# Feed-forward up-projection: pair 2 moved to the seven-product scheme, spare weight-buffer schedule adjusted, intermediate dumps for the first pairs

A Trainium2 kernel in Tile, reviewed for correctness before it was run.

## The reference

~~~python
import math
import jax, jax.numpy as jnp
from jax import lax
import numpy as np
D_MODEL = 1024
BATCH = 1
SEQ = 512
DEPTH = 1
N_MIXERS = 2
N_ATTN_LAYERS = (DEPTH + N_MIXERS - 1) // N_MIXERS
N_SSM_LAYERS = DEPTH // N_MIXERS
ATTN_HEAD_DIM = 64
ATTN_HEADS = D_MODEL // ATTN_HEAD_DIM
Q_BLOCK = 128
SSM_EXPAND = 2
SSM_D_INNER = SSM_EXPAND * D_MODEL
SSM_HEAD_DIM = 64
SSM_HEADS = SSM_D_INNER // SSM_HEAD_DIM
SSM_GROUPS = 8
SSM_STATE = 128
SSM_CONV = 4
SSM_CHUNK = 128
SSM_XBC = SSM_D_INNER + 2 * SSM_GROUPS * SSM_STATE
FFN_DIM = 2816
FFN_CONV = 3
PLE_DIM = 256
LN_EPS = 1e-5
RMS_EPS = 1e-5
DEEPNORM_ALPHA = (2 * DEPTH) ** 0.25
DEEPNORM_BETA = (8 * DEPTH) ** -0.25
kernel_name = "fox_ssd_interleaved_deepnorm_trunk"
def layer_norm(x, g, b):
    xf = x.astype(jnp.float32)
    mu = jnp.mean(xf, axis=-1, keepdims=True)
    var = jnp.mean(jnp.square(xf - mu), axis=-1, keepdims=True)
    return ((xf - mu) * lax.rsqrt(var + LN_EPS) * g + b).astype(x.dtype)
def causal_dwconv(u, w, b):
    K = w.shape[0]
    S = u.shape[1]
    up = jnp.pad(u, ((0, 0), (K - 1, 0), (0, 0)))
    out = b
    for k in range(K):
        out = out + up[:, k:k + S] * w[k]
    return out
def fox_mixer(x, w_in, b_f, w_out):
    Bsz, S, _ = x.shape
    H, Dh = ATTN_HEADS, ATTN_HEAD_DIM
    proj = x @ w_in
    q, k, v, f_logit = jnp.split(proj, [D_MODEL, 2 * D_MODEL, 3 * D_MODEL], axis=-1)
    q = q.reshape(Bsz, S, H, Dh).transpose(0, 2, 1, 3)
    k = k.reshape(Bsz, S, H, Dh).transpose(0, 2, 1, 3)
    v = v.reshape(Bsz, S, H, Dh).transpose(0, 2, 1, 3)
    log_f = jax.nn.log_sigmoid(f_logit.astype(jnp.float32) + b_f)
    c = jnp.cumsum(log_f, axis=1).transpose(0, 2, 1)
    nb = S // Q_BLOCK
    qb = q.reshape(Bsz, H, nb, Q_BLOCK, Dh).transpose(2, 0, 1, 3, 4)
    cqb = c.reshape(Bsz, H, nb, Q_BLOCK).transpose(2, 0, 1, 3)
    kpos = jnp.arange(S)
    scale = 1.0 / math.sqrt(Dh)
    def block(args):
        qi, cqi, bi = args
        s = jnp.einsum('bhqd,bhkd->bhqk', qi, k).astype(jnp.float32) * scale
        s = s + cqi[..., None] - c[:, :, None, :]
        qpos = bi * Q_BLOCK + jnp.arange(Q_BLOCK)
        s = jnp.where(kpos[None, :] <= qpos[:, None], s, -jnp.inf)
        pr = jax.nn.softmax(s, axis=-1)
        return jnp.einsum('bhqk,bhkd->bhqd', pr.astype(v.dtype), v)
    o = lax.map(block, (qb, cqb, jnp.arange(nb)))
    o = o.transpose(1, 0, 3, 2, 4).reshape(Bsz, S, D_MODEL)
    return o @ w_out
def ssd_scan(xh, dt, A, Bm, Cm):
    Bsz, S = xh.shape[0], xh.shape[1]
    G, R, P, N, Q = SSM_GROUPS, SSM_HEADS // SSM_GROUPS, SSM_HEAD_DIM, SSM_STATE, SSM_CHUNK
    nc = S // Q
    def to_chunks(t):
        return jnp.moveaxis(t.reshape((Bsz, nc, Q) + t.shape[2:]), 1, 0)
    xc = to_chunks(xh.reshape(Bsz, S, G, R, P))
    dtc = to_chunks(dt.reshape(Bsz, S, G, R))
    Bc = to_chunks(Bm)
    Cc = to_chunks(Cm)
    A_g = A.reshape(G, R)
    tri = jnp.tril(jnp.ones((Q, Q), dtype=bool))[None, :, :, None, None]
    def step(state, inp):
        x_, dt_, B_, C_ = inp
        acum = jnp.cumsum(dt_ * A_g, axis=1)
        seg = acum[:, :, None] - acum[:, None, :]
        L = jnp.exp(jnp.where(tri, seg, -jnp.inf))
        CB = jnp.einsum('btgn,bsgn->btsg', C_, B_)
        y_intra = jnp.einsum('btsg,btsgr,bsgr,bsgrp->btgrp', CB, L, dt_, x_)
        y_inter = jnp.einsum('btgn,bgrpn,btgr->btgrp', C_, state, jnp.exp(acum))
        w_end = jnp.exp(acum[:, -1:] - acum) * dt_
        new_state = state * jnp.exp(acum[:, -1])[..., None, None] + \
            jnp.einsum('bsgn,bsgr,bsgrp->bgrpn', B_, w_end, x_)
        return new_state, (y_intra + y_inter).astype(jnp.float32)
    state0 = jnp.zeros((Bsz, G, R, P, N), jnp.float32)
    _, y = lax.scan(step, state0, (xc, dtc, Bc, Cc))
    return jnp.moveaxis(y, 0, 1).reshape(Bsz, S, SSM_HEADS, P)
def ssd_mixer(x, w_in, conv_w, conv_b, dt_bias, A_log, D_skip, norm_w, w_out):
    Bsz, S, _ = x.shape
    GN = SSM_GROUPS * SSM_STATE
    proj = x @ w_in
    z, xBC, dt_raw = jnp.split(proj, [SSM_D_INNER, SSM_D_INNER + SSM_XBC], axis=-1)
    xBC = jax.nn.silu(causal_dwconv(xBC, conv_w, conv_b))
    xs, Bm, Cm = jnp.split(xBC, [SSM_D_INNER, SSM_D_INNER + GN], axis=-1)
    dt = jax.nn.softplus(dt_raw.astype(jnp.float32) + dt_bias)
    A = -jnp.exp(A_log.astype(jnp.float32))
    xh = xs.reshape(Bsz, S, SSM_HEADS, SSM_HEAD_DIM)
    y = ssd_scan(xh, dt, A,
                 Bm.reshape(Bsz, S, SSM_GROUPS, SSM_STATE),
                 Cm.reshape(Bsz, S, SSM_GROUPS, SSM_STATE))
    y = y + D_skip[:, None] * xh
    y = y.reshape(Bsz, S, SSM_D_INNER) * jax.nn.silu(z.astype(jnp.float32))
    yg = y.reshape(Bsz, S, SSM_GROUPS, SSM_D_INNER // SSM_GROUPS)
    yg = yg * lax.rsqrt(jnp.mean(jnp.square(yg), axis=-1, keepdims=True) + RMS_EPS)
    y = yg.reshape(Bsz, S, SSM_D_INNER) * norm_w
    return y.astype(x.dtype) @ w_out
def conv_ffn(x, w_up, conv_w, conv_b, w_down):
    u, g = jnp.split(x @ w_up, [FFN_DIM], axis=-1)
    g = causal_dwconv(g, conv_w, conv_b)
    return (jax.nn.gelu(g, approximate=False) * u) @ w_down
def setup_inputs(seed: int = 0) -> dict:
    key = jax.random.key(seed)
    ks = iter(jax.random.split(key, 40))
    def nrm(shape, scale):
        return jax.random.normal(next(ks), shape, jnp.float32) * scale
    D, H = D_MODEL, ATTN_HEADS
    NA, NB = N_ATTN_LAYERS, N_SSM_LAYERS
    beta = DEEPNORM_BETA
    x = nrm((BATCH, SEQ, D), 1.0)
    p = nrm((DEPTH, BATCH, SEQ, PLE_DIM), 1.0)
    attn_w_in = nrm((NA, D, 3 * D + H), D ** -0.5)
    attn_w_in = attn_w_in.at[:, :, 2 * D:3 * D].multiply(beta)
    attn_b_f = jax.random.uniform(next(ks), (NA, H), jnp.float32, 1.0, 6.0)
    attn_w_out = nrm((NA, D, D), beta * D ** -0.5)
    ssm_in_dim = 2 * SSM_D_INNER + 2 * SSM_GROUPS * SSM_STATE + SSM_HEADS
    ssm_w_in = nrm((NB, D, ssm_in_dim), D ** -0.5)
    ssm_conv_w = nrm((NB, SSM_CONV, SSM_XBC), SSM_CONV ** -0.5)
    ssm_conv_b = nrm((NB, SSM_XBC), 0.02)
    dt0 = jnp.exp(jax.random.uniform(next(ks), (NB, SSM_HEADS), jnp.float32,
                                     math.log(1e-3), math.log(1e-1)))
    ssm_dt_bias = dt0 + jnp.log(-jnp.expm1(-dt0))
    ssm_A_log = jnp.log(jax.random.uniform(next(ks), (NB, SSM_HEADS), jnp.float32, 1.0, 16.0))
    ssm_D = 1.0 + nrm((NB, SSM_HEADS), 0.1)
    ssm_norm_w = 1.0 + nrm((NB, SSM_D_INNER), 0.05)
    ssm_w_out = nrm((NB, SSM_D_INNER, D), beta * SSM_D_INNER ** -0.5)
    ln_mix_g = 1.0 + nrm((DEPTH, D), 0.05)
    ln_mix_b = nrm((DEPTH, D), 0.02)
    ffn_w_up = nrm((DEPTH, D, 2 * FFN_DIM), D ** -0.5)
    ffn_conv_w = nrm((DEPTH, FFN_CONV, FFN_DIM), FFN_CONV ** -0.5)
    ffn_conv_b = nrm((DEPTH, FFN_DIM), 0.02)
    ffn_w_down = nrm((DEPTH, FFN_DIM, D), beta * FFN_DIM ** -0.5)
    ln_ffn_g = 1.0 + nrm((DEPTH, D), 0.05)
    ln_ffn_b = nrm((DEPTH, D), 0.02)
    ple_w_proj = nrm((DEPTH, PLE_DIM, D), beta * PLE_DIM ** -0.5)
    ple_w_gate = nrm((DEPTH, D, D), D ** -0.5)
    ple_b_gate = nrm((DEPTH, D), 0.02)
    return {"x": x, "p": p,
            "attn_w_in": attn_w_in, "attn_b_f": attn_b_f, "attn_w_out": attn_w_out,
            "ssm_w_in": ssm_w_in, "ssm_conv_w": ssm_conv_w, "ssm_conv_b": ssm_conv_b,
            "ssm_dt_bias": ssm_dt_bias, "ssm_A_log": ssm_A_log, "ssm_D": ssm_D,
            "ssm_norm_w": ssm_norm_w, "ssm_w_out": ssm_w_out,
            "ln_mix_g": ln_mix_g, "ln_mix_b": ln_mix_b,
            "ffn_w_up": ffn_w_up, "ffn_conv_w": ffn_conv_w, "ffn_conv_b": ffn_conv_b,
            "ffn_w_down": ffn_w_down, "ln_ffn_g": ln_ffn_g, "ln_ffn_b": ln_ffn_b,
            "ple_w_proj": ple_w_proj, "ple_w_gate": ple_w_gate, "ple_b_gate": ple_b_gate}
def reference(x, p, attn_w_in, attn_b_f, attn_w_out, ssm_w_in, ssm_conv_w, ssm_conv_b,
              ssm_dt_bias, ssm_A_log, ssm_D, ssm_norm_w, ssm_w_out, ln_mix_g, ln_mix_b,
              ffn_w_up, ffn_conv_w, ffn_conv_b, ffn_w_down, ln_ffn_g, ln_ffn_b,
              ple_w_proj, ple_w_gate, ple_b_gate):
    for i in range(DEPTH):
        j = i // N_MIXERS
        if i % N_MIXERS == 0:
            mix = fox_mixer(x, attn_w_in[j], attn_b_f[j], attn_w_out[j])
        else:
            mix = ssd_mixer(x, ssm_w_in[j], ssm_conv_w[j], ssm_conv_b[j], ssm_dt_bias[j],
                            ssm_A_log[j], ssm_D[j], ssm_norm_w[j], ssm_w_out[j])
        x = layer_norm(DEEPNORM_ALPHA * x + mix, ln_mix_g[i], ln_mix_b[i])
        ffn = conv_ffn(x, ffn_w_up[i], ffn_conv_w[i], ffn_conv_b[i], ffn_w_down[i])
        x = layer_norm(DEEPNORM_ALPHA * x + ffn, ln_ffn_g[i], ln_ffn_b[i])
        gate = jax.nn.sigmoid(x @ ple_w_gate[i] + ple_b_gate[i])
        x = x + gate * (p[i] @ ple_w_proj[i])
    return x
_drawn_inputs = setup_inputs
def setup_inputs(seed=0):
    import zlib
    import numpy as np
    out = dict(_drawn_inputs(seed))
    spreads = {}
    factors = {'ln_mix_b': 2.848, 'ffn_conv_b': 8.0, 'ln_ffn_b': 3.073, 'ple_b_gate': 24.513}
    for name, (base, spread) in spreads.items():
        noise = np.random.default_rng([zlib.crc32(name.encode()), seed]).standard_normal(out[name].shape)
        drawn = base * np.exp(spread * noise) if base else spread * noise
        out[name] = __import__('jax').numpy.asarray(drawn.astype(out[name].dtype))
    for name, factor in factors.items():
        out[name] = (out[name] * factor).astype(out[name].dtype)
    return out
~~~

## The kernel before

This version passed the check below.

Parts that the change does not touch are left out, as marked.

~~~python
import itertools
import math
from contextlib import ExitStack
import concourse.bass as bass
import concourse.tile as tile
from concourse import mybir
from concourse._compat import with_exitstack
F32 = mybir.dt.float32
F32R = mybir.dt.float32r
BF16 = mybir.dt.bfloat16
AF = mybir.ActivationFunctionType
ALU = mybir.AluOpType
AX = mybir.AxisListType.X
P = 128
S = 512
D = 1024
H = 16
DH = 64
F = 2816
PLE = 256
NT = S // P
KD = D // P
NF = F // P
PAIRS = (range(0, 3), range(3, 6), range(6, 9))
REST = range(18, 22)
CHUNKS = (None,) + ((1,) * 8 + (0, 1, 2, 1),) * 2 + ((1, 1, 2, 1, 2, 2, 2, 1),)
UP_PAIRS = (1, 3, 4, 5, 6, 7, 8, 9)
KEPT = (1, 3, 4, 5, 6)
IN_DRAM = (7, 8)
BESIDE = {2: (0, 2, 3), 3: (0, 2, 3), 4: (0, 2, 3), 5: (0, 2), 6: (0, 2, 3), 7: (0, 2), 8: (0, 2, 3),
          9: (0, 2, 3), 10: (0, 2)}
DMA_PAIRS = (1, 2)
APART = (1, 3, 4, 5, 6, 7, 8, 9)
HALF = S // 2
ALPHA = 2.0 ** 0.25
EPS = 1e-5
SCALE = 1.0 / math.sqrt(DH)
NEG = -1.0e30
BIG = 3.0e38
UNIT = 1024
WARM = 14
V_HEADS = ((0, 7), (7, 5), (12, 4))
OUT_FIRST = {14: (0, 1), 15: (2, 3), 16: (4,), 17: (5, 6)}
RAW_BUFS = 4
COPIES = (2, 3)
COPIES_LATE = (5, 7, 9, 11)
BANKS = ("six", "six", "two", "six", "six", "six", "two", "six")
SPLIT_BUFS = 5
PT = ((0, 896, 512), (128, 512, 384), (256, 256, 256), (256, 0, 256))
PT_N = 1408
class Weights:
    def __init__(self, tc, pool):
        self.tc, self.nc, self.pool = tc, tc.nc, pool
        self.units, self.raw, self.parts = [], {}, {}
        self.loaded = self.cut = 0
        self.more, self.pieces = {}, {}
    def add(self, src, n=UNIT, inner=None, make=None, home=None, by_dma=False):
        self.units.append((src, n, inner, make, home, by_dma))
        return len(self.units) - 1
    def load_to(self, i):
        while self.loaded < min(i, len(self.units)):
            src, n, inner, make, _, _ = self.units[self.loaded]
            if self.loaded in self.more:
                t = self.more[self.loaded]()
            else:
                t = self.pool.tile([P, UNIT], F32, tag="raw", name=f"raw{self.loaded}", bufs=RAW_BUFS)
            c = 0
            for part, w, *queue in src if isinstance(src, list) else [(src, n)]:
                v = t[:, c:c + w]
                if len(part.shape) == 3:
                    v = v.rearrange("p (a b) -> p a b", b=part.shape[-1])
                (queue[0] if queue else self.nc.sync).dma_start(v, part)
                c += w
            if make is not None:
                make(None)
            self.raw[self.loaded] = t
            self.loaded += 1
    def make(self, i):
        if i < len(self.units) and i not in self.pieces and self.units[i][3] is not None:
            self.load_to(i + 1)
            self.pieces[i] = self.units[i][3](self.raw[i])
    def cut_to(self, i):
        while self.cut < min(i, len(self.units)):
            self.load_to(self.cut + 1)
            self.make(self.cut)
            self.make(self.cut + 1)
            src, n, inner, make, home, by_dma = self.units[self.cut]
            t = self.raw.pop(self.cut)
            behind = ExitStack()
            if home is not None:
                hi, lo, first = home()
                behind.enter_context(self.tc.issue_after(first))
            else:
                hi, lo = [self.pool.tile([P, UNIT], F32R, tag=g, name=f"{g}{self.cut}", bufs=SPLIT_BUFS)
                          for g in ("whi", "wlo")]
            c = 0
            for piece in [t[:, :n]] if make is None else self.pieces.pop(self.cut):
                e = c + piece.shape[-1]
                self.nc.scalar.activation(hi[:, c:e], piece, AF.Copy)
                if by_dma:
                    self.nc.scalar.activation(lo[:, c:e], piece, AF.Copy, scale=-1.0)
                    self.nc.gpsimd.dma_start(lo[:, c:e].rearrange("p (a b) -> p a b", b=inner), src,
                                             accum_op=ALU.add)
                else:
                    self.nc.vector.tensor_sub(lo[:, c:e], piece, hi[:, c:e].bitcast(F32))
                c = e
            behind.close()
            self.parts[self.cut] = (hi, lo)
            self.cut += 1
    def get(self, i, ahead=1):
        self.cut_to(i + 1 + ahead)
        raw = [u for u in range(self.cut, len(self.units)) if u not in self.more]
        self.load_to(raw[RAW_BUFS - 1] if len(raw) >= RAW_BUFS else len(self.units))
        return self.parts[i]
@with_exitstack
def trunk_layer(ctx: ExitStack, tc: tile.TileContext, xT, x2d, pT, w0, wqk, wv1, wv2, bf, wo, wup, cwb,
                wdn, wpl, wg, bg, gm, bm, gf, bff, out):
    nc = tc.nc
    def three(ps, whi, wlo, xhi, xlo, start, stop, weights_move=False, lo_first=False, on=False):
        pairs = ((wlo, xhi), (whi, xlo), (whi, xhi)) if lo_first else ((whi, xhi), (whi, xlo), (wlo, xhi))
        for n, (w, x) in enumerate(pairs):
            lhsT, rhs = (x, w) if weights_move else (w, x)
            nc.tensor.matmul(ps, lhsT, rhs, start=start and n == 0, stop=stop and n == 2,
                             skip_group_check=on)
    base = ctx.enter_context(tc.tile_pool(name="base", bufs=1))
    psum = ctx.enter_context(tc.tile_pool(name="psum", bufs=6, space=bass.MemoryType.PSUM))
    turns = itertools.cycle(BANKS)
    def bank(name, tag=None):
        tag = tag or next(turns)
        return psum.tile([P, 512], F32, tag=tag, name=name, bufs={"six": 6, "two": 2}[tag])
    def half_rows(w, k0, n, cols):
        return w[k0 * P:(k0 + n) * P, cols * 512:(cols + 1) * 512].rearrange("(k p) c -> p k c", p=P)
    W = Weights(tc, base)
# ... lines 134 to 143 left out
    VF = V_HEADS[0][1] * DH + H
# ... lines 145 to 154 left out
    def t12(b11, i, op=nc.vector.tensor_sub):
        def make(t):
            if t is None:
                to = side(i)
                if len(b11.shape) == 3:
                    to = to.rearrange("p (a b) -> p a b", b=P)
                nc.sync.dma_start(to, b11)
                return None
            t1, t2 = t[:, :512], side(i)
# ... lines 164 to 195 left out
    def up_units(j):
# ... lines 197 to 201 left out
                    lambda q: W.add([(kept[j, i][:, 1, :], 512) for i in range(2)]))
        def unit(f, q, make=None):
            return W.add(wup[f, 1 - q], inner=P, make=make, by_dma=make is None and j in DMA_PAIRS)
        add = nc.vector.tensor_add
        return (lambda q: unit(f0, q), lambda q: unit(f1, q, t12(wup[f0, 1 - q][:, :4], 3 + q, add)),
                lambda q: unit(f1, q, up_t3),
                lambda q: W.add([(wup[f0, 1 - i][:, 4:], 512) for i in range(2)], make=t4(3, op=add)))
    dram = ctx.enter_context(tc.tile_pool(name="dram", bufs=1, space=bass.MemoryType.DRAM))
    kept = {(j, q): dram.tile([P, 4, 512], F32, name=f"kept{j}_{q}")
            for j in KEPT + IN_DRAM for q in range(2)}
    gq = {f"t{n}": dram.tile([P, 4, 512], F32, name=f"gt{n}") for n in range(1, 5)}
    steps = itertools.cycle(range(16, 32))
    def quad(g, k, n):
        src = gq[g] if g in gq else half_rows(wg, 4 * int(g[1]) - 4, 4, int(g[2]) - 1)
        return src[:, k:k + n, :]
    def gate_copies():
        for to, src in (("t1", "b11"), ("t2", "b22"), ("t4", "b21"), ("t3", "b22")):
            for k in (0, 2):
                seen = yield
                with tc.issue_after(nc.gpsimd.tensor_copy(small[:, 48:49], seen).ins):
                    nc.gpsimd.dma_start(quad(to, k, 2), quad(src, k, 2))
        yield
    def up_copies():
        for j in IN_DRAM:
            for q in range(2):
                for n in range(2):
                    queue = nc.sync if j == IN_DRAM[0] else nc.gpsimd
                    queue.dma_start(kept[j, q][:, 2 * n:2 * n + 2, :].rearrange("p a (k b) -> p (a k) b", b=P),
                                    wup[2 * j + n, 1 - q])
                    yield
    def sums_beside():
        def blocks(j):
            for to, src in ((0, None), (2, None), (3, 0), (1, 3)):
                for q in range(2):
                    t = kept[j, q]
                    if src is None:
                        yield (t[:, to, :].rearrange("p (k b) -> p k b", b=P),
                               wup[2 * j + 1, 1 - q][:, 2 * to:2 * to + 4])
                    else:
                        yield t[:, to, :], t[:, src, :]
        def gates():
            for to, src in (("t1", "b12"), ("t2", "t1"), ("t4", "t2"), ("t3", "b12")):
                for k in range(4):
                    yield quad(to, k, 1), quad(src, k, 1)
        seen = yield
        for to, src in itertools.chain(*[blocks(j) for j in IN_DRAM], gates()):
            m = next(steps)
            nc.scalar.activation(small[:, m:m + 1], zeros[:, :1] if seen is None else seen, AF.Copy)
            with tc.issue_after(nc.gpsimd.tensor_copy(small[:, m + 32:m + 33], small[:, m:m + 1]).ins):
                nc.gpsimd.dma_start(to, src, accum_op=ALU.add)
            seen = yield
    u_up, u_dn = {}, [[] for _ in PAIRS]
    for part in range(4):
        fs = range(6 * part, min(6 * part + 6, NF))
        todo = down_units(part - 1) if part else []
        for i in range(2 * len(fs)):
            f, q = fs[i // 2], i % 2
            j, n = f // 2, i % 4
            if j in UP_PAIRS:
                stages = up_units(j)
                for st, sq in (((0, 0),), ((0, 1),), ((1, 0), (1, 1)), ((2, 0), (2, 1)))[n]:
                    u_up[j, st, sq] = stages[st](sq)
            else:
                u_up[f, q] = W.add(wup[f, 1 - q], inner=P, by_dma=j in DMA_PAIRS)
            for _ in range(CHUNKS[part][i] if part else 0):
                if todo:
                    more = todo.pop(0)
                    if more is None:
                        u_dn[part - 1].append((u_dn[part - 1][-1][0], 512))
                    else:
                        src, c, make = more
                        u_dn[part - 1].append((W.add(src, n=c, inner=512, make=make), 0))
            if j in UP_PAIRS and n == 3:
                u_up[j, 3, 0] = u_up[j, 3, 1] = stages[3](0)
        assert not todo
    def spare(u, n):
        W.more[u] = lambda: aside[0][:, n:n + 2, :].rearrange("p a b -> p (a b)")
    u = u_up[0, 1] + 5
    while u < len(W.units):
        spare(u, 5)
        both = u_up[3, 3, 0] < u + 3 < u_up[9, 1, 0] - 5 or u + 3 > u_up[9, 3, 0] + 5
        if both:
            spare(u + 3, 3)
        u += 6 if both else 5
    u_r = [[W.add(half_rows(wdn, k, 2, n), inner=512) for k in REST[::2]] for n in range(2)]
    extra, last_cut = [], []
    def apart(i):
        return lambda: [t[:, i] for t in extra] + [last_cut[0]]
    u_p = W.add(pT.rearrange("(k p) t -> p k t", p=P), inner=S, home=apart(0))
    u_pl = [W.add(half_rows(wpl, 0, 2, n), inner=512, home=apart(1 + n)) for n in range(2)]
    u_g = {}
    for g in ("b11", "b21", "t1", "t2", "b22", "t3", "t4"):
        src = gq[g] if g in gq else half_rows(wg, 4 * int(g[1]) - 4, 4, int(g[2]) - 1)
        u_g[g] = [W.add(src[:, 2 * j:2 * j + 2, :]) for j in range(2)]
    tiles = (2, 3, 0, 1)
    tz = tiles[-1]
    tl = slice(tz * P, tz * P + P)
    u_p1 = W.add(pT.rearrange("(k p) t -> p k t", p=P)[:, :, tl], n=2 * P, inner=P)
    u_pl1 = W.add(half_rows(wpl, 0, 2, 0), inner=512)
    zeros = base.tile([P, P], F32, name="zeros")
    nc.vector.memset(zeros, 0.0)
    idle = nc.const_aps.tensor(1.0, [P, 1], BF16)
    warm = bank("warm")
    for _ in range(WARM):
        nc.tensor.matmul(warm[:, :256], idle.to_broadcast([P, P]), idle.to_broadcast([P, 256]),
                         start=True, stop=True)
    ones = base.tile([P, P], F32, name="ones")
    nc.vector.memset(ones, 1.0)
    ident = base.tile([P, P], F32, name="ident")
    nc.gpsimd.affine_select(ident, ones, pattern=[[1, P]], base=0, channel_multiplier=-1,
                            compare_op=ALU.is_equal, fill=0.0)
    small = base.tile([P, 96], F32, name="neghalf")
    neghalf = small[:, :1]
    nc.vector.memset(neghalf, -0.5)
    xh = base.tile([P, KD, S], F32R, tag="xh", name="xh")
    xl = base.tile([P, KD, S], F32R, tag="xl", name="xl")
    edge = ctx.enter_context(tc.tile_pool(name="edge", bufs=1, side="right"))
    edge.tile([P, 120], F32, name="edge")
    oT = ExitStack()
    opool = oT.enter_context(tc.tile_pool(name="opool", bufs=1, side="right"))
    oh = opool.tile([P, KD, S], F32R, name="oh")
    ol = opool.tile([P, KD, S], F32R, name="ol")
    att = ExitStack()
    ap = att.enter_context(tc.tile_pool(name="attn", bufs=2, side="right"))
    V = ap.tile([P, NT, H, 2, DH], F32R, name="V", bufs=1)
    mask = ap.tile([P, S], F32, name="mask", bufs=1)
    nc.gpsimd.memset(mask[:, :S - P], 0.0)
    nc.gpsimd.affine_select(mask[:, S - P:], zeros, pattern=[[-1, P]], base=0, channel_multiplier=1,
                            compare_op=ALU.is_ge, fill=NEG)
    bf_sb = ap.tile([H, 128], F32, name="bf_sb", bufs=1)[:, :1]
    xraw = {}
    def load_x(k):
        xraw[k] = ap.tile([P, S], F32, tag=("KA", "QA")[k % 2], name=f"xraw{k}")
        if k:
            nc.sync.dma_start(xraw[k], xT[k * P:(k + 1) * P, :])
    def cut_x(k, c=slice(0, S)):
        if k == 1 or c.stop == HALF:
            nc.vector.tensor_copy(xh[:, k, c], xraw[k][:, c])
        else:
            nc.scalar.activation(xh[:, k, c], xraw[k][:, c], AF.Copy)
        return nc.vector.tensor_sub(xl[:, k, c], xraw[k][:, c], xh[:, k, c].bitcast(F32)).ins
    load_x(0)
    nc.sync.dma_start(xraw[0][:, :HALF], xT[:P, :HALF])
    W.load_to(2)
    nc.sync.dma_start(xraw[0][:, HALF:], xT[:P, HALF:])
    load_x(1)
    W.load_to(3)
    load_x(2)
    W.load_to(4)
    load_x(3)
    nc.sync.dma_start(bf_sb, bf)
    cut_x(0, slice(0, HALF))
    W.cut_to(2)
    cut_first = cut_x(0, slice(HALF, S))
    logits = {}
    fl_all = ap.tile([P, 128], F32, name="f", bufs=1)
    proj, last_v = {}, []
    def value_rows(n, amid=None):
        h0, nh = V_HEADS[n]
        w = VF if n == 0 else wv[n].shape[1]
        pv = [bank(f"pv{t}_{n}") for t in range(NT)]
# ... lines 363 to 365 left out
        for k in range(KD):
# ... lines 367 to 381 left out
            def first_pair(qh, ql, c0, b):
                for s in range(2):
                    a = slice(c0 + s * P, c0 + (s + 1) * P)
                    three(proj[0, s][:, b], qh[:, a], ql[:, a], xh[:, k, b], xl[:, k, b],
                          k == 0 and b.start == 0, k in (0, KD - 1), lo_first=k > 0,
                          on=k > 0 or b.start > 0)
            if n == 0 and k == 0:
                qh, ql = W.parts[u_0[0]]
                for i in range(2):
                    first_pair(qh, ql, 0, slice(i * HALF, (i + 1) * HALF))
                    some((2 * i, 2 * i + 1))
            else:
# ... lines 394 to 396 left out
                some((1, 2, 3))
            if n == 0 and k == 0:
                with tc.issue_after(cut_first):
                    cut_x(1)
            if amid is not None and k == KD // 2:
                amid()
        for t in range(NT):
# ... lines 404 to 411 left out
    KB = [ap.tile([P, S], F32R, name=f"KB{i}", bufs=1) for i in range(2)]
    QB = [ap.tile([P, S], F32R, name=f"QB{i}", bufs=1) for i in range(2)]
    PTh = [ap.tile([P, PT_N], F32R, name=f"PTh{i}", bufs=1) for i in range(2)]
    PTl = [ap.tile([P, PT_N], F32R, name=f"PTl{i}", bufs=1) for i in range(2)]
# ... lines 416 to 422 left out
    def keep_load(queue=nc.sync):
# ... lines 424 to 427 left out
        if to_keep:
            (j, q), to = to_keep.pop(0)
            ab = (ap.tile([P, UNIT], F32, name=f"ka{j}_{q}", tag="keep", bufs=1),
                  base.tile([P, UNIT], F32, name=f"kb{j}_{q}", tag="raw", bufs=RAW_BUFS))
            for n, t in enumerate(ab):
                nc.sync.dma_start(t.rearrange("p (a b) -> p a b", b=P), wup[2 * j + n, 1 - q])
            in_work.append((to, ab))
    def keep_sums(first=last_mask):
# ... lines 436 to 456 left out
    def stack(h):
# ... lines 458 to 460 left out
        QA = ap.tile([P, S], F32R, tag="QA", name=f"QA{h}")
        KA = ap.tile([P, S], F32R, tag="KA", name=f"KA{h}")
        qb, kb = QB[h % 2], KB[h % 2]
        nc.sync.dma_start(kb[64:66, :].bitcast(F32), cr[h:h + 1, 2:4, :].bitcast(F32))
        nc.sync.dma_start(qb[66:68, :].bitcast(F32), cr[h:h + 1, 0:2, :].bitcast(F32))
        nc.scalar.activation(QA[a], pq, AF.Copy, scale=SCALE)
        nc.scalar.activation(KA[a], pk, AF.Copy)
        if j:
            nc.sync.dma_start(QA[b].bitcast(F32), QA[a].bitcast(F32))
            nc.sync.dma_start(kb[0:64].bitcast(F32), KA[a].bitcast(F32))
        else:
            nc.scalar.activation(QA[b], pq, AF.Copy, scale=SCALE)
# ... lines 473 to 477 left out
    def scores(h):
        QA, KA, qb, kb = stacks.pop(h)
        pr = ap.tile([P, 10 * P], F32, tag="pr", name=f"pr{h}")
        nm = ap.tile([P, NT], F32, tag="nm", name=f"nm{h}")
        ls = ap.tile([P, NT], F32, tag="ls", name=f"ls{h}")
# ... lines 483 to 492 left out
        for i in range(NT):
            w = (i + 1) * P
            ps = tiles[i][0]
            behind = ExitStack()
            if h % 2 and last_sum:
                behind.enter_context(tc.issue_after(last_sum[0]))
            last_mask[:] = [nc.vector.tensor_tensor_reduce(
# ... lines 500 to 505 left out
        rl = ap.tile([P, NT], F32, tag="rl", name=f"rl{h}")
# ... lines 507 to 528 left out
    def values(h):
# ... lines 530 to 532 left out
        for j in range(NT):
            q0, o, w = PT[j]
            for n, p in enumerate((th, tl)):
                nc.tensor.matmul(ps[:, q0:], V[:, j, h], p[:, o:o + w], start=j == 0 and n == 0,
                                 stop=j == NT - 1 and n == 1)
        a = slice(j2 * 64, j2 * 64 + 64)
        if j2 == 0:
            outs[m] = ap.tile([P, S], F32, tag="o", name=f"o_{m}", bufs=1)
# ... lines 541 to 558 left out
    cr = ap.tile([H, 4, S], F32R, name="cr", bufs=1)
    fa = ap.tile([H, S], F32, tag="KA", name="fa")
    fb = ap.tile([H, S], F32, tag="QA", name="fb")
# ... lines 562 to 570 left out
    fz = ap.tile([H, S], F32, tag="KA", name="fz")
    nc.vector.memset(fz, 0.0)
    fc = ap.tile([H, S], F32, tag="QA", name="fc")
# ... lines 574 to 588 left out
    for h in range(H + 2):
# ... lines 590 to 592 left out
        if h < H:
# ... lines 594 to 597 left out
            if h in COPIES_LATE:
                with tc.issue_after(last_scale[0]):
                    next(copies)
            if s == 0 and h != 2:
                keep_sums()
                keep_load()
        elif s == 0:
            keep_sums()
            keep_load()
        if m + 1 < KD and h != 2:
            project(m + 1, s)
        for k in OUT_FIRST.get(h, ()):
            out_first(k)
        if s == 1 and h + 1 < H:
            stack(h + 1)
        if 1 <= h < H + 1:
            turn(h - 1)
        if h >= 2:
            values(h - 2)
        if s == 1 and h + 1 < H:
            stack(h + 2)
        if h == H:
            y = base.tile([P, NT, D], F32, tag="xh", name="y")
            for t in range(NT):
                nc.sync.dma_start(y[:, t, :], x2d[t * P:(t + 1) * P, :])
    ap.tile([P, 80], F32, name="pad", bufs=1)
    att.close()
    post = ctx.enter_context(tc.tile_pool(name="post", bufs=1))
    def row(t, src):
        nc.sync.dma_start(t, src[0:1, :].to_broadcast([P, D]))
        return t
    cw = post.tile([P, 128], F32, name="cw")[:, :NF * 4].rearrange("p (f c) -> p f c", c=4)
    nc.sync.dma_start(cw, cwb)
    stats = {}
    def add_half(t, n, ps, first):
# ... lines 633 to 637 left out
    def half_stats(t, n):
        if n == 0:
            stats[t] = post.tile([P, 2, 6], F32, tag="st", name=f"st{t}", bufs=NT)
        nc.vector.bn_stats(stats[t][:, n, :], y[:, t, n * 512:(n + 1) * 512])
    def norm(t, g, b, meanwhile=None):
        mv = post.tile([P, 4], F32, tag="mv", name="mv", bufs=2)
# ... lines 644 to 664 left out
    x1h = post.tile([P, KD, S], F32R, tag="xh", name="x1h")
    x1l = post.tile([P, KD, S], F32R, tag="xl", name="x1l")
    post.tile([P, 48], F32, name="lead")
    spool = ctx.enter_context(tc.tile_pool(name="spool", bufs=1))
    def cut_tiles(kind, n, bufs, name, dtype=F32R, pool=spool):
        return [pool.tile([P, n, HALF], dtype, tag=f"{kind}{g}", name=f"{name}{g}", bufs=bufs) for g in "hl"]
# ... lines 671 to 676 left out
    rpool = rows.enter_context(tc.tile_pool(name="rows", bufs=1))
    g1, b1 = [row(rpool.tile([P, D], F32, name=n), src) for n, src in (("g1", gm), ("b1", bm))]
# ... lines 679 to 686 left out
    for t in range(NT):
        ps = bank(f"ap{t}")
        tk = slice(t * P, (t + 1) * P)
        for k in range(KD):
            hi, lo = W.get(u_o[1][k // 2])
            c = slice(k % 2 * 512, k % 2 * 512 + 512)
            three(ps, hi[:, c], lo[:, c], oh[:, k, tk], ol[:, k, tk], k == 0, k == KD - 1,
                  weights_move=True)
            if t > 1 and k == 3:
                flip(t - 2, x1h, x1l, xt)
        add_half(t, 1, ps, True)
# ... lines 698 to 704 left out
    aside.append(base.tile([P, 8, 512], F32, tag="xl", name="side"))
    hpool = ctx.enter_context(tc.tile_pool(name="hpool", bufs=1, side="right"))
    ups = {}
    def up(f, s, c=slice(0, S), amid=None):
        if (f, s) not in ups:
            ups[f, s] = bank(f"{'gu'[s]}{f}", "two" if f >= 6 else None)
        hi, lo = W.get(u_up[f, s], 4 if f > 1 else 2)
        for k in range(KD):
            w = slice(k * P, (k + 1) * P)
            three(ups[f, s][:, c], hi[:, w], lo[:, w], x1h[:, k, c], x1l[:, k, c], k == 0, k == KD - 1)
            if amid is not None and k == 3:
                flip(*amid)
    def conv(f):
        pg = ups.pop((f, 0))
        a = gates[f] = hpool.tile([P, S], F32, tag="a", name=f"a{f}", bufs=2)
# ... lines 720 to 744 left out
    def up_step(j, st, s, E, amid=None):
        if st == 0:
            ups[j, s] = bank(f"{'gu'[s]}{2 * j}", "two" if j > 2 else None)
        ps = ups[j, s]
        z, x = ps[:, :HALF], ps[:, HALF:]
        hi, lo = W.get(u_up[j, st, s], 4)
        first, second = slice(0, HALF), slice(HALF, S)
        def go(to, col, on, a=None, sn=None):
            for k in range(4):
# ... lines 754 to 756 left out
                else:
                    mh, ml = [v[:, a[0] + k, a[1]] for v in (x1h, x1l)]
                three(to, hi[:, w], lo[:, w], mh, ml, k == 0 and not on, k == 3, on=on)
        e = E[:, (1 - s) * 2 * S:(2 - s) * 2 * S]
        c1 = side(7)[:, s * HALF:(s + 1) * HALF]
        if st == 0:
            go(z, 1, False, a=(4, first))
# ... lines 764 to 767 left out
            if amid is not None:
                amid()
            nc.vector.tensor_add(c1 if j in APART else e[:, :HALF], x, c1)
        elif st == 1:
            go(z, 0, True, sn=0)
            go(x, 1, True, sn=1)
            nc.scalar.activation(e[:, S:S + HALF], x, AF.Copy, scale=-1.0)
            nc.scalar.activation(e[:, S + HALF:], z, AF.Copy, scale=-1.0)
            if j in APART:
                nc.scalar.activation(e[:, :HALF], c1, AF.Copy)
        elif st == 2:
            go(z, 1, True, sn=3)
            go(x, 0, True, sn=2)
            nc.vector.tensor_sub(e[:, S:], e[:, S:], ps)
        else:
            go(x, s, True, a=(4, second))
            del ups[j, s]
            nc.scalar.activation(e[:, HALF:S], x, AF.Copy)
    def conv_of(f, E):
        c = slice(f % 2 * S, f % 2 * S + S)
# ... lines 788 to 791 left out
    def operand_sums(E):
        def e(n):
            return E[:, n * HALF:(n + 1) * HALF]
        a21, a11, a22, a12, s1, s2, s3, s4 = [e(n) for n in range(8)]
        nc.vector.tensor_add(s1, a21, a22)
# ... lines 797 to 799 left out
    def operand_parts(ops, E):
        e3 = E.rearrange("p (a b) -> p a b", b=HALF)
        for (h, l), src in zip(ops, (e3[:, 1:4:2, :], e3[:, 2:3, :], e3[:, 4:, :])):
            nc.scalar.activation(h, src, AF.Copy)
            nc.vector.tensor_sub(l, src, h.bitcast(F32))
    def down(part, ops):
# ... lines 806 to 810 left out
        def chain(b, a, us, col, n):
            j, (u, c0) = us[n]
            last = n == k - 1
            hi, lo = W.get(u, 3 if last and us is ua and part == 2 else 4)
            c = slice(c0 + col * 512, c0 + col * 512 + 512)
            xh, xl = ops[j][a[0]]
            for i in range(2):
                tk = slice(i * P, (i + 1) * P)
                on = (b, i) in opened
                three(acc[b, i], hi[:, c], lo[:, c], xh[:, a[1], tk], xl[:, a[1], tk], n == 0 and not on,
                      last, weights_move=True, on=on)
                if last:
                    opened.add((b, i))
        def give(b, half, n):
            for i in range(2):
                t = 2 * (1 - half) + i
                add_half(t, n, acc[b, i], part == 0 and (t, n) not in seen)
                seen.add((t, n))
        phases = ((ua, (("x", A11, 0), ("y", A12, 1)), (("x", 0, 0), ("y", 0, 0))),
# ... lines 830 to 839 left out
                yield
    before = None
    pending = []
    beside = sums_beside()
    next(beside)
    ordered = ExitStack()
    for part in range(4):
        ops = []
        slots = iter(CHUNKS[part] or ())
        def between():
            if next(place) in BESIDE.get(j, ()):
                beside.send(None)
            for _ in range(next(slots, 0)):
                next(before)
        def cut_rest(E, n, w, d=1):
            e, h, l = [v[:, n:w:d, :] for v in (E.rearrange("p (a b) -> p a b", b=HALF), *ops[-1])]
            first = nc.scalar.activation(h, e, AF.Copy).ins
            nc.vector.tensor_sub(l, e, h.bitcast(F32))
            return first
        for f in range(6 * part, min(6 * part + 6, NF)):
            q, j = f % 2, f // 2
            if q == 0:
                place = itertools.count()
            if f == 2:
                ordered.enter_context(tc.manual_schedule(
                    engines={mybir.EngineType.DVE, mybir.EngineType.Activation}))
            if q == 0 and j not in APART and part < 3:
                E = hpool.tile([P, 8 * HALF], F32, tag="E", name=f"E{j}")
            if f == 0:
                a, b = slice(0, HALF), slice(HALF, S)
                up(0, 0, a)
                up(0, 1, a)
                up(1, 0, a, (3, x1h, x1l, xt))
                up(0, 0, b)
                up(0, 1, b)
                up(1, 0, b)
                conv(0)
                product(0, E[:, :S])
                continue
            if j in UP_PAIRS:
                if q == 0:
                    up_step(j, 0, 0, E)
                    between()
                    up_step(j, 0, 1, E, (lambda: operand_sums(E)) if j in APART[:-1] else None)
                    if j == APART[-1]:
                        operand_sums(E)
                    if j in APART:
                        operand_parts(pending.pop(), E)
                        E = hpool.tile([P, 8 * HALF], F32, tag="E", name=f"E{j}")
                    between()
                    continue
                for st in (1, 2):
                    up_step(j, st, 0, E)
                    up_step(j, st, 1, E)
                    if st == 1:
                        between()
                between()
                conv_of(f, E)
                up_step(j, 3, 0, E)
                product_of(f, E)
                up_step(j, 3, 1, E)
                conv_of(f - 1, E)
                product_of(f - 1, E)
            else:
                if f > 1:
                    up(f, 0)
                n = 4 * (j - 3 * part) + 2 * q
                late = part and any(sum(CHUNKS[part][:n], i) % 3 == 2 for i in range(CHUNKS[part][n]))
                if not late:
                    conv(f)
                between()
                if f == 20:
                    cut_rest(E, 0, 4)
                    E = hpool.tile([P, 8 * HALF], F32, tag="E", name=f"E{j}")
                if late:
                    conv(f)
                up(f, 1)
                product(f, E[:, q * S:(q + 1) * S])
            if f == 1:
                x_sums()
            if q:
                if part < 3:
                    ops.append([cut_tiles("A", 2, 3, f"a{j}"), cut_tiles("B", 1, 5, f"b{j}", pool=hpool),
                                cut_tiles("S", 4, 4, f"s{j}")])
                    if j + 1 in APART:
                        pending.append(ops[-1])
                    else:
                        operand_sums(E)
                        operand_parts(ops[-1], E)
                else:
                    if j == APART[-1]:
                        ops.append(cut_tiles("S", 4, 4, f"s{j}"))
                        continue
                    ops.append(cut_tiles("S", 4, 4, f"s{j}"))
                    for n in (1, 0):
                        last_cut[:] = [cut_rest(E, n, 4, 2)]
            if j not in UP_PAIRS:
                between()
        if part < 3:
            before = down(part, ops)
    ordered.close()
    gb = hpool.tile([P, 2, D], F32, tag="E", name="g2b2")
    g2, b2 = row(gb[:, 0, :], gf), row(gb[:, 1, :], bff)
    x2h = post.tile([P, KD, S], F32R, tag="xh", name="x2h")
    x2l = post.tile([P, KD, S], F32R, tag="xl", name="x2l")
    for t in cut_tiles("X", 16, 1, "more", pool=hpool):
        extra.append(t.rearrange("p (a b) c -> p a (b c)", b=UNIT // HALF))
    firsts, seconds = tiles[:2], tiles[2:]
    x2t = {t: v.rearrange("p a (b c) -> p (a b) c", c=P)
           for t, v in zip(firsts, cut_tiles("S", 4, 4, "x2t", F32))}
    bgs, s12 = [v.rearrange("p a b -> p (a b)") for v in cut_tiles("S", 4, 4, "bgs", F32)]
    row(bgs, bg)
    for i, t in enumerate(tiles):
        tk = slice(t * P, (t + 1) * P)
        for n in range(2):
            ps = bank(f"r{t}_{n}", "six")
            for k in range(len(REST)):
                hi, lo = W.get(u_r[n][k // 2])
                c = slice(k % 2 * 512, k % 2 * 512 + 512)
                three(ps, hi[:, c], lo[:, c], *[v[:, 2 * (k % 2) + t // 2, t % 2 * P:t % 2 * P + P]
                                              for v in ops[k // 2]], k == 0, k == len(REST) - 1,
                      weights_move=True)
            add_half(t, n, ps, False)
            beside.send(y[:, t, n * 512:n * 512 + 1])
            half_stats(t, n)
        norm(t, g2, b2)
        if i == 0:
            W.cut_to(u_pl[1] + 1)
        if i > 1:
            flip(tiles[i - 2], x2h, x2l, x2t)
        if i == 2:
            W.cut_to(u_g["b11"][0] + 1)
    pl = base.tile([P, NT, D], F32, tag="xl", name="pl")
    b12 = pl[:, tz, 0:512]
    nc.vector.tensor_add(b12, bgs[:, 0:512], bgs[:, 512:1024])
    def embed(ps, up, ul, p0, pw, lo_c=0, w=512):
        ph, plo = W.parts[up]
        hi, lo = W.get(ul)
        for k in range(2):
            c = slice(k * 512 + lo_c, k * 512 + lo_c + w)
            pk = slice(k * pw + p0, k * pw + p0 + P)
            three(ps, hi[:, c], lo[:, c], ph[:, pk], plo[:, pk], k == 0, k == 1, weights_move=True)
    def embedding(n, t, seed=None):
        ps = bank(f"pl{t}_{n}", "six")
        embed(ps, u_p, u_pl[n], t * P, S)
        nc.scalar.activation(pl[:, t, n * 512:(n + 1) * 512], ps, AF.Copy)
        if seed is not None:
            nc.scalar.activation(ps, seed, AF.Copy)
        return ps
    whole = cut_tiles("A", 2, 3, "w21", F32)
    sg = []
    def second(i):
        t = seconds[i]
        tk = slice(t * P, (t + 1) * P)
        pa, pb = [bank("nt", "two") for _ in range(2)]
        for n, ps in enumerate((pa, pb)):
            for k in range(4):
                nc.tensor.transpose(ps[:, k * P:(k + 1) * P], y[:, t, (4 * n + k) * P:(4 * n + k + 1) * P], ident)
        a21 = whole[i].rearrange("p a b -> p (a b)")
        nc.scalar.activation(a21, pa, AF.Copy)
        pb3 = pb.rearrange("p (k c) -> p k c", c=P)
# ... lines 1001 to 1018 left out
    def gate(ps, i, a, u, on=True, lo_c=0, w=512):
# ... lines 1020 to 1025 left out
        for k in range(4):
            hi, lo = W.get(u_g[u][k // 2], 3)
            c = slice(k % 2 * 512 + lo_c, k % 2 * 512 + lo_c + w)
            three(ps[:, lo_c:lo_c + w], hi[:, c], lo[:, c], xs[0][:, k, :], xs[1][:, k, :], k == 0 and not on,
                  k == 3, weights_move=True, on=on)
    def finish(n, t, e, emb, lo_c=0, w=512):
# ... lines 1032 to 1034 left out
        nc.vector.tensor_add(y[:, t, c0], y[:, t, c0], e[0])
        (nc.sync if n == 0 and t in seconds else nc.gpsimd).dma_start(out[t * P:(t + 1) * P, c0], y[:, t, c0])
    def emb(n, t):
        return pl[:, t, n * 512:(n + 1) * 512]
    def a_tile(name):
        return hpool.tile([P, S], F32, tag="a", name=name, bufs=2)
# ... lines 1041 to 1113 left out
def kernel(**inputs):
# ... lines 1115 to 1119 left out
    args = [nc.dram_tensor(n, v.shape, mybir.dt.from_np(v.dtype), kind="ExternalInput").ap()
            for n, v in arrays.items()]
    args.append(nc.dram_tensor("out", (S, D), F32, kind="ExternalOutput").ap())
# ... lines 1123 to 1127 left out
~~~

## The change

Pair 2 (columns f = 4, 5) joins the pairs whose up-projection uses the seven-product block scheme, so it streams seven weight units and opens two PSUM banks instead of four. The operand sums of pair 1 are now deferred into it, as the other entries of `APART` take over those of the pair before. The rule that lends rows 3 and 4 of the side tile to prefetched weights now starts after pair 2's last unit. Each of the first four pairs also copies its `E` tile to a DRAM scratch tile for inspection.

~~~diff
--- before.py
+++ after.py
@@ -23,15 +23,15 @@
 NF = F // P
 PAIRS = (range(0, 3), range(3, 6), range(6, 9))
 REST = range(18, 22)
 CHUNKS = (None,) + ((1,) * 8 + (0, 1, 2, 1),) * 2 + ((1, 1, 2, 1, 2, 2, 2, 1),)
-UP_PAIRS = (1, 3, 4, 5, 6, 7, 8, 9)
+UP_PAIRS = (1, 2, 3, 4, 5, 6, 7, 8, 9)
 KEPT = (1, 3, 4, 5, 6)
 IN_DRAM = (7, 8)
 BESIDE = {2: (0, 2, 3), 3: (0, 2, 3), 4: (0, 2, 3), 5: (0, 2), 6: (0, 2, 3), 7: (0, 2), 8: (0, 2, 3),
           9: (0, 2, 3), 10: (0, 2)}
 DMA_PAIRS = (1, 2)
-APART = (1, 3, 4, 5, 6, 7, 8, 9)
+APART = (1, 2, 3, 4, 5, 6, 7, 8, 9)
 HALF = S // 2
 ALPHA = 2.0 ** 0.25
 EPS = 1e-5
 SCALE = 1.0 / math.sqrt(DH)
@@ -278,9 +278,9 @@
         W.more[u] = lambda: aside[0][:, n:n + 2, :].rearrange("p a b -> p (a b)")
     u = u_up[0, 1] + 5
     while u < len(W.units):
         spare(u, 5)
-        both = u_up[3, 3, 0] < u + 3 < u_up[9, 1, 0] - 5 or u + 3 > u_up[9, 3, 0] + 5
+        both = u_up[2, 3, 0] < u + 3 < u_up[9, 1, 0] - 5 or u + 3 > u_up[9, 3, 0] + 5
         if both:
             spare(u + 3, 3)
         u += 6 if both else 5
     u_r = [[W.add(half_rows(wdn, k, 2, n), inner=512) for k in REST[::2]] for n in range(2)]
@@ -916,8 +916,11 @@
                 up(f, 1)
                 product(f, E[:, q * S:(q + 1) * S])
             if f == 1:
                 x_sums()
+            if q and j < 4:
+                dbg = dram.tile([P, 8 * HALF], F32, name=f"dbg{j}")
+                nc.sync.dma_start(dbg, E)
             if q:
                 if part < 3:
                     ops.append([cut_tiles("A", 2, 3, f"a{j}"), cut_tiles("B", 1, 5, f"b{j}", pool=hpool),
                                 cut_tiles("S", 4, 4, f"s{j}")])
~~~

## The check

The check is the build for the chip, then a run in the instruction-level simulator with its race detector on. The run must end, and the outputs must be finite and agree with the reference within bounds. The ways it can end:

A. it passes
B. a data race: two accesses to the same memory (SBUF, PSUM or DRAM) that nothing orders, a PSUM bank conflict among them
C. a semaphore race: a wait that different increments can meet, or an increment or clear that is not ordered with a wait and can change what the wait sees
D. deadlock or hang: instructions wait on each other for ever, whether the build finds the cycle, the simulator stops, or the run times out
E. NaN or inf turns up in an output or on the way
F. wrong values: finite, but they differ from the reference by more than the check allows
G. a read of memory that was never written or still holds another tile's data, or an access out of bounds
H. the build refuses the kernel: no space, an operand or instruction that the hardware rules do not allow, or a check of the builder such as low-precision accumulation
I. the chip stops the program with an error

## The review, before the run

**The `E` dump (least trust).** The new lines run at the end of each odd f with j < 4: `nc.sync.dma_start(dbg, E)`. `E` is `[P, 8 * HALF]`, which is 2048 columns, and the DMA reads all of them.

- For j = 0 the visible writes are `product(0, E[:, :S])` and, at f = 1, `product(f, E[:, q * S:(q + 1) * S])`. They cover columns 0..1023.
- Columns 1024..2047 are s1..s4, which `operand_sums(E)` writes. Since `j + 1 in APART` holds for j = 0, that call is deferred through `pending` to pair 1's `up_step(j, 0, 1, ...)`. It is traced after the dump.
- The dump therefore reads 1024 columns that this tile has not written. Dependency tracking cannot help, because no earlier writer exists.
- `hpool` is on the right side, where `oh`, `ol` and the attention tiles lived. The unread-before bytes most likely still belong to one of those, and the simulator refuses such a read.
- For j = 1, 2, 3, `up_step` writes both 1024-column halves of `E` (`e[:, :HALF]`, `e[:, HALF:S]`, `e[:, S:]`), so those dumps are covered.

**Side rows 3 and 4.** Pair 2 is neither in `KEPT` nor in `IN_DRAM`, so it takes the path pair 9 takes. `t12(..., 3 + q, add)` loads into `side(3 + q)` and names it `t2`, and `t4(3, op=add)` apparently reads both rows back. They are live until unit `u_up[2,3,0]` is made.

Numbering from `u_up[0,0]` = 0, with one unit per stage call:
- Pair 1 is 4..10. Pair 2 is 11..17, with stage 1 at 13 and 14 and stage 3 at 17. Pair 3 begins at 18, and 19 is a down unit.
- The spare loop visits u = 6, 11, 16. At 16, u + 3 = 19 > 17, so unit 19 is lent rows 3 and 4.
- `up_step(1, 3, 0)` calls `get(10, 4)`, which leaves cut = 15. The units not in `more` from there are 15, 17, 18, 20, so `load_to(20)` issues unit 19's load.
- Only units up to 15 have been made by then. Unit 17 is made when 16 is cut, so it would read rows already overwritten by unit 19.

That is a second fault, giving finite wrong values for pair 2. Pair 9's guards carry margins of 5; this one has none. The old bound placed 29 against 25, where the lookahead does not reach too early. This fault comes later in the run than the j = 0 dump.

**Checked and found safe.**
- Spare rows 5 and 6: units 6, 11, 16, 22 are each loaded after the previous holder is cut.
- `between()` still runs four times for pair 2, so `BESIDE[2]` still sends three times. Part 0 has no down slots.
- PSUM: pair 2 draws two banks from `turns` instead of four. This shifts the later rotation, but both tags have enough buffers for two open accumulators.
- `E` hand-over: pair 1 is put in `pending`, and pair 2 pops it before taking a new `E`, as pair 3 already did. The single `E` slot additionally waits for the dump DMA, which depends on nothing later.
- `by_dma` applies only to pair 2's stage 0, where `make is None`; the source and inner size match the old units.
- The dump tiles have distinct names, matching shape and dtype, and sit in DRAM. No SBUF is added.
- No semaphore is written by hand; tracked reads and writes order the dump against later reuse of `E`.
- Numerics: pair 2 uses the same split arithmetic as the other pairs.

Two suspicions remain open. The unwritten half of `E` comes first in time and stops the run if the simulator rejects the read. Otherwise the overwritten rows give wrong outputs.

A 6%, B 2%, C 1%, D 4%, E 6%, F 27%, G 51%, H 2%, I 1%

Forecast: G.

## The result

The version read memory that it had not written, or went out of bounds.

~~~text
RuntimeError: Attempt to read data for sbuf tensor E0_2747 (id: 302) accessed memory that's potentially conflicting with
  - oh_113 (line 322, id: 12)
  - ol_114 (line 323, id: 13)
~~~

## The repair

A later version passed the same check. Against the failing version:

~~~diff
--- before.py
+++ after.py
@@ -273,19 +273,19 @@
                         u_dn[part - 1].append((W.add(src, n=c, inner=512, make=make), 0))
             if j in UP_PAIRS and n == 3:
                 u_up[j, 3, 0] = u_up[j, 3, 1] = stages[3](0)
         assert not todo
     def spare(u, n):
         W.more[u] = lambda: aside[0][:, n:n + 2, :].rearrange("p a b -> p (a b)")
     u = u_up[0, 1] + 5
     while u < len(W.units):
         spare(u, 5)
-        both = u_up[2, 3, 0] < u + 3 < u_up[9, 1, 0] - 5 or u + 3 > u_up[9, 3, 0] + 5
+        both = u_up[2, 3, 0] + 6 < u + 3 < u_up[9, 1, 0] - 6 or u + 3 > u_up[9, 3, 0] + 6
         if both:
             spare(u + 3, 3)
         u += 6 if both else 5
     u_r = [[W.add(half_rows(wdn, k, 2, n), inner=512) for k in REST[::2]] for n in range(2)]
     extra, last_cut = [], []
     def apart(i):
         return lambda: [t[:, i] for t in extra] + [last_cut[0]]
     u_p = W.add(pT.rearrange("(k p) t -> p k t", p=P), inner=S, home=apart(0))
     u_pl = [W.add(half_rows(wpl, 0, 2, n), inner=512, home=apart(1 + n)) for n in range(2)]
@@ -911,21 +911,18 @@
                 if f == 20:
                     cut_rest(E, 0, 4)
                     E = hpool.tile([P, 8 * HALF], F32, tag="E", name=f"E{j}")
                 if late:
                     conv(f)
                 up(f, 1)
                 product(f, E[:, q * S:(q + 1) * S])
             if f == 1:
                 x_sums()
-            if q and j < 4:
-                dbg = dram.tile([P, 8 * HALF], F32, name=f"dbg{j}")
-                nc.sync.dma_start(dbg, E)
             if q:
                 if part < 3:
                     ops.append([cut_tiles("A", 2, 3, f"a{j}"), cut_tiles("B", 1, 5, f"b{j}", pool=hpool),
                                 cut_tiles("S", 4, 4, f"s{j}")])
                     if j + 1 in APART:
                         pending.append(ops[-1])
                     else:
                         operand_sums(E)
                         operand_parts(ops[-1], E)
~~~

## Which parts matter

Each of these was run through the same check:

- only the part of the repair at lines 282 to 282 (from `both = u_up[2, 3, 0] < u + 3 < u_up[9, 1, 0] - 5 or u + 3 > u_up[9, 3,`) of the failing version: read memory that it had not written, or went out of bounds, as before
- only the part of the repair at lines 920 to 922 (from `if q and j < 4:`) of the failing version: gave wrong values ("output 0 (1, 512, 1024): relative error 1.085e-01 (under 2e-2 is asked for); farthest at (0, 294, 77): 0.45513564348220825 for -0.8100851774215698")

## Why

**The fault behind the message.** The added lines are `dbg = dram.tile([P, 8 * HALF], F32, name=f"dbg{j}")` and `nc.sync.dma_start(dbg, E)`, under `if q and j < 4:`. The tool names `E0_2747`, and a tile called `E0` comes from `name=f"E{j}"` at j = 0. The failing read is therefore pair 0's dump, placed at the end of the trip f = 1.

`E` has 8 * 256 = 2048 columns. Before the dump, f = 0 writes `product(0, E[:, :S])`, columns 0 to 511. The trip f = 1 writes `product(f, E[:, q * S:(q + 1) * S])`, columns 512 to 1023.

Columns 1024 to 2047 are s1 to s4, which `operand_sums(E)` fills. For j = 0 the test `if j + 1 in APART` holds, so `pending.append(ops[-1])` runs instead. The sums wait for pair 1's `up_step(j, 0, 1, E, (lambda: operand_sums(E)) ...)`, which is later in code order. The dump thus reads 1024 columns that have no earlier writer in this tile, and dependency tracking has nothing to wait for.

`E` lives in `hpool`, on the right side, where `opool` with `oh` and `ol` had been. The unwritten bytes still belong to those tiles, and the message lists exactly `oh_113` and `ol_114`.

**What removes it.** Deleting the three dump lines removes the read itself. Nothing in the printed code reads `dbg`, so this is a cure, not a silencing. The line at 282 has no part in this message: with that part of the repair alone, the read was refused as before.

**A second fault behind it.** With only the dump deleted, the run ended with a relative error of 1.085e-01. The `both = ...` line is therefore needed too.

The likely course, counting units from `u_up[0, 0]` = 0, is as follows.
- Pair 1 takes units 4 to 10 and pair 2 takes 11 to 17. Unit 18 is pair 3's first. Unit 19 is the first down unit, if the first entry of `todo` is not `None`.
- Pair 2's stage 1 keeps blocks in `side(3 + q)`, and its unit 17 is built by `t4(3, op=add)`.
- The spare loop reaches u = 6, 11, 16. At 16, `u_up[2, 3, 0] < u + 3` reads 17 < 19, so unit 19 is loaded into rows 3 and 4.
- `up_step(1, 3, 0)` calls `get(10, 4)`, which cuts units up to 14 and leaves `cut` at 15. The units from there that are not in `more` are 15, 17, 18, 20, so `load_to(20)` issues unit 19's load.
- Unit 17 is made only when unit 16 is cut, during a later `get`. It would then read rows already overwritten.

Every access is ordered as written, so nothing races; the order itself is wrong, and the values stay finite.

With `u_up[2, 3, 0] + 6` the test at u = 16 is 23 < 19, which fails. At u = 21 it is 23 < 24, so unit 24 is the first to borrow the rows. Unit 17 is made during `get(12, 4)`, and neither that call nor an earlier one loads unit 24.

**Not settled.** The bodies of `side`, `t4` and `up_t3` are left out, so the reads of rows 3 and 4 are inferred. The repaired line also moves both pair 9 bounds from 5 to 6. No run separates the three bounds, so whether the pair 9 changes are needed is open.

## On a chip

The dump alone would probably do no harm on a chip: it would copy stale bytes of `oh` and `ol` into a scratch tile that no printed code reads, and for a related case, a DMA that runs past the end of its tensor, the Trainium skill's DMA page says that it runs and reads whatever is allocated there. The second fault would most likely do harm, because the overwriting of the rows, as inferred above, is an ordering in the code itself and the run without the dump gave wrong values; that no chip run is shown applies to both.

## The review in hindsight

The review was right, in letter and in cause. The deciding step was to list which columns of `E` had been written before the j = 0 dump, and to see that `j + 1 in APART` defers `operand_sums(E)` past it. Its candidates for the owners of the stale bytes, `oh`, `ol` and the attention tiles, included the two that the tool names.

It further found an independent fault in the spare-row bound, and the run with only the dump removed gave wrong values, as that analysis predicts. It put the two in the right order: the dump stops the run first.

One real gap remains. It noted "Pair 9's guards carry margins of 5" and did not recount them. Pair 2 grew from four units to seven, which shifts every later unit number, so those bounds deserved a recount as well. The repair moves them by one; whether that was needed is not shown.

The chance of 51% for G was also low for a read whose missing writer had been closed by quoted lines.

## What to carry to other kernels

A debugging copy is a real read: before adding one, list which columns of the tile have been written at that point on every trip, above all on the first trip and where a later step fills part of the tile. A shared tile lent out by unit number needs its bounds recounted when units are inserted, with the prefetch distance included: compare when the borrower's load is issued with when the last reader of the rows is built. When a first fault stops the run, it can hide a second, so removing the refused read alone does not show that the rest is right.
